# A change to a kernel

A Trainium2 kernel in Tile. Each change is traced through the code before it is run; then its result is given, and at the end why.

## The inputs

From the reference program:

~~~python
D_MODEL = 1024
BATCH = 1
SEQ = 256
DEPTH = 2
CHUNK = 64
Q_BLOCK = 128
ROPE_THETA = 10000.0
RMS_EPS = 1e-6
D_FF = 2816
DA_HEADS = 4
DA_HEAD_DIM = 64
DA_V_DIM = 2 * DA_HEAD_DIM
DA_WIDTH = DA_HEADS * DA_V_DIM
ML_HEADS = 4
ML_QK_DIM = 64
ML_V_DIM = 128
ML_WIDTH = ML_HEADS * ML_V_DIM
ML_CONV = 4
ML_QK_COLS = 2 * ML_HEADS * ML_QK_DIM
MIX_WIDTH = DA_WIDTH + ML_WIDTH
COLS = (DA_HEADS * 2 * DA_HEAD_DIM, DA_HEADS * 2 * DA_HEAD_DIM, DA_WIDTH,
        ML_QK_COLS, ML_WIDTH, ML_WIDTH, 2 * ML_HEADS)
SPLIT_IDX = tuple(int(s) for s in np.cumsum(COLS)[:-1])
IN_COLS = int(sum(COLS))
kernel_name = 'hybrid_diffattn_mlstm_macaron'
_drawn_inputs = setup_inputs
def setup_inputs(seed: int = 0) -> dict:
    key = jax.random.key(seed)
    ks = jax.random.split(key, 13)
    f32 = jnp.float32
    x = jax.random.normal(ks[0], (BATCH, SEQ, D_MODEL), f32)
    ffn_w_in = jax.random.normal(ks[1], (DEPTH, 2, D_MODEL, 2 * D_FF), f32) * D_MODEL ** -0.5
    ffn_w_out = jax.random.normal(ks[2], (DEPTH, 2, D_FF, D_MODEL), f32) * D_FF ** -0.5
    norm_gains = 1.0 + 0.05 * jax.random.normal(ks[3], (DEPTH, 6, D_MODEL), f32)
    mix_w_in = jax.random.normal(ks[4], (DEPTH, D_MODEL, IN_COLS), f32) * D_MODEL ** -0.5
    mix_w_out = jax.random.normal(ks[5], (DEPTH, MIX_WIDTH, D_MODEL), f32) * MIX_WIDTH ** -0.5
    da_lambda = 0.1 * jax.random.normal(ks[6], (DEPTH, 4, DA_HEAD_DIM), f32)
    da_subln_g = 1.0 + 0.05 * jax.random.normal(ks[7], (DEPTH, DA_V_DIM), f32)
    ml_conv_w = jax.random.normal(ks[8], (DEPTH, ML_CONV, ML_QK_COLS), f32) * ML_CONV ** -0.5
    ml_conv_b = 0.01 * jax.random.normal(ks[9], (DEPTH, ML_QK_COLS), f32)
    ml_gate_b = jnp.concatenate([
        0.1 * jax.random.normal(ks[10], (DEPTH, ML_HEADS), f32),
        jax.random.uniform(ks[11], (DEPTH, ML_HEADS), f32, minval=3.0, maxval=6.0)], axis=-1)
    ml_norm_g = 1.0 + 0.05 * jax.random.normal(ks[12], (DEPTH, ML_V_DIM), f32)
    return {'x': x, 'ffn_w_in': ffn_w_in, 'ffn_w_out': ffn_w_out, 'norm_gains': norm_gains,
            'mix_w_in': mix_w_in, 'mix_w_out': mix_w_out, 'da_lambda': da_lambda,
            'da_subln_g': da_subln_g, 'ml_conv_w': ml_conv_w, 'ml_conv_b': ml_conv_b,
            'ml_gate_b': ml_gate_b, 'ml_norm_g': ml_norm_g}
def setup_inputs(seed=0):
    import zlib
    import numpy as np
    out = dict(_drawn_inputs(seed))
    spreads = {}
    factors = {'ml_conv_b': 7.249}
    for name, (base, spread) in spreads.items():
        noise = np.random.default_rng([zlib.crc32(name.encode()), seed]).standard_normal(out[name].shape)
        drawn = base * np.exp(spread * noise) if base else spread * noise
        out[name] = __import__('jax').numpy.asarray(drawn.astype(out[name].dtype))
    for name, factor in factors.items():
        out[name] = (out[name] * factor).astype(out[name].dtype)
    return out
~~~

## The kernel

This version passes the check below. Parts that the changes do not touch are left out, as marked.

~~~python
import contextlib
import math
import numpy as np
import concourse.bass as bass
from concourse import mybir
F32 = mybir.dt.float32
F32R = mybir.dt.float32r
AF = mybir.ActivationFunctionType
ALU = mybir.AluOpType
AX = mybir.AxisListType
PSUM = bass.MemoryType.PSUM
P = 128
D = 1024
S = 256
NT = S // P
L = 2
DFF = 2816
NC_FF = DFF // 256
KT = D // P
CH = 64
# ... lines 21 to 26 stand in the diff
PIECES_MIX = 2 * len(MIX_GROUPS) + 4
PIECES_LAYER = 2 * PIECES_FFN + PIECES_MIX
C1 = (("wg", (L, KT, 8)), ("rope", (2, NT, 64)), ("convw", (L, 4, 4)), ("convb", (L, 4)),
      ("gda", (L,)), ("gml", (L,)), ("gateb", (L, 8)))
def _lam_init(l):
    return 0.8 - 0.6 * math.exp(-0.3 * l)
def _pack(inp):
# ... lines 34 to 39 left out
    def ffn(at, l, f):
# ... lines 41 to 46 left out
        for piece in order + [b[NC_FF - 1]]:
            w[at] = piece
            at += 1
    for l in range(L):
        at = l * PIECES_LAYER
        ffn(at, l, 0)
        at += PIECES_FFN
        for n, lo in enumerate(MIX_GROUPS):
# ... lines 55 to 71 left out
    rope = np.stack([np.concatenate([cos, cos], 1), np.concatenate([-sin, sin], 1)])
# ... lines 73 to 79 left out
    parts = {
        "wg": m_in[:, :, 3072:3080].reshape(L, KT, P, 8).transpose(2, 0, 1, 3),
        "rope": rope.reshape(2, NT, P, 64).transpose(2, 0, 1, 3),
        "convw": np.asarray(inp["ml_conv_w"]).reshape(L, 4, 4, P).transpose(3, 0, 2, 1),
        "convb": np.asarray(inp["ml_conv_b"]).reshape(L, 4, P).transpose(2, 0, 1),
        "gda": np.asarray(inp["da_subln_g"]).T,
        "gml": np.asarray(inp["ml_norm_g"]).T,
        "gateb": everywhere(inp["ml_gate_b"]),
    }
    arrays["c1"] = np.concatenate([parts[n].reshape(P, -1) for n, _ in C1], 1)
    arrays["mask"] = mask
    arrays["scan"] = np.ascontiguousarray(np.broadcast_to(scan.reshape(1, 512), (36, 512)))
    return arrays
class _Trunk:
    def __init__(self, tc, a, out, pools):
        self.tc, self.nc, self.a, self.out = tc, tc.nc, a, out
        self.const, self.wr, self.wl, self.wh, self.tr, self.k2, self.k4, self.ded, self.hp, self.sm, self.ps = pools
        self.piece_at = 0
        self.n = 0
        self.turns = []
        self.halves = 0
        self.lend = True
# ... lines 102 to 108 stand in the diff
        tag, bufs = self.TAGS.get(nm, ("k2", 4))
        return self.k2.tile(list(shape), dt, tag=tag, bufs=bufs, name=self.name(nm))
    def t4(self, nm, shape):
        return self.k4.tile(list(shape), F32, tag="k4", name=self.name(nm))
    def small(self, nm, shape, bufs=None):
        return self.sm.tile(list(shape), F32, tag=nm, name=self.name(nm))
    def junk_tile(self, n=512):
        return self.k2.tile([P, n], mybir.dt.bfloat16, tag="junk", bufs=2, name=self.name("junk"))
    def bank(self, tag, shape=(P, 512)):
        return self.ps.tile(list(shape), F32, tag=tag, name=self.name(tag))
    def bank_pin(self):
        return self.ps.tile([P, 512], F32, tag="pin", bufs=2, name=self.name("pin"))
    def bank_tr(self, shape=(P, 512)):
        return self.ps.tile(list(shape), F32, tag="ptr", bufs=2, name=self.name("ptr"))
    def bank_bk(self, shape=(P, 512)):
        return self.ps.tile(list(shape), F32, tag="bk", bufs=4, name=self.name("bk"))
    def constants(self):
        t = self.const.tile([P, P + L * 3 * KT], F32, name="c_0")
        self.nc.sync.dma_start(t, self.a["c0"])
        self.ident, self.gpre = t[:, 0:P], t[:, P:]
    def constants_mix(self):
# ... lines 130 to 132 left out
        at = 0
# ... lines 134 to 143 left out
        nc.gpsimd.tensor_scalar(self.gml, self.gml, 0.5, None, op0=ALU.mult)
        self.wgh = self.const.tile([P, L, KT, 8], F32R, name="c_wgh")
        self.wgl = self.const.tile([P, L, KT, 8], F32R, name="c_wgl")
        ia = nc.scalar.activation(self.wgh, self.wg, AF.Copy)
        iv = nc.vector.tensor_tensor(self.wgl, self.wg, self.wgh.bitcast(F32), op=ALU.subtract)
        mraw = self.t2("mraw", (P, P))
# ... lines 150 to 152 left out
        nc.scalar.activation(self.mask, mraw, AF.Copy)
        self.after(nc.scalar.activation(self.identr, self.ident, AF.Copy), [ia])
        lamv = self.t2("lamv", (P, L, 4, 64))
        self.after(nc.sync.dma_start(lamv.rearrange("p l a b -> p l (a b)"), a["lam"].partition_broadcast(P)), [self.load])
        prod = self.t2("lamp", (P, L, 2, 64))
        nc.vector.tensor_tensor(prod, lamv[:, :, 0::2, :], lamv[:, :, 1::2, :], op=ALU.mult)
        sums = self.const.tile([P, L, 2], F32, name="c_lams")
        nc.vector.tensor_reduce(sums, prod, axis=AX.X, op=ALU.add)
        self.lamsum = sums
        self.neglam = self.const.tile([P, L], F32, name="c_neglam")
        self.g2 = self.ded.tile([P, NT, 2, 2, 32], F32, name="g2")
        nc.gpsimd.memset(self.g2, 0.0)
# ... lines 165 to 182 stand in the diff
            self.tc.add_manual_dep(ins.ins, o.ins.name, mybir.DependencyInfo(
                mybir.DependencyClass.NoSync, mybir.DependencyReason.DATA), reason="turn")
    def table(self, name, last=None):
        self.loaded = self.nc.scalar.preload_act_table_set(name)
        self.after(self.loaded, self.users + ([last] if last else []))
        self.users = []
    def func(self, *args, **kw):
        i = self.nc.scalar.activation(*args, **kw)
        self.after(i, [self.loaded])
        self.users.append(i)
        return i
    def piece(self):
        parts = self.begin_piece()
        return [parts(), parts()]
    def begin_piece(self):
        nc, i = self.nc, self.piece_at
        self.piece_at += 1
        step = 1024
        if i in self.early:
            raw, step = self.early[i], 512
        else:
            raw = self.raw_tile(i)
            self.load = nc.sync.dma_start(raw.rearrange("p a b -> p (a b)"), self.a["w"][i])
        js = iter(range(2))
        def part():
            j = next(js)
            if self.lend and self.halves % 10 in (2, 5, 8):
                lo = self.k4.tile([P, 1024], F32R, tag="k4", name=f"wl_{i}_{j}")
                hi = self.k4.tile([P, 1024], F32R, tag="k4", name=f"wh_{i}_{j}")
            else:
                lo = self.wl.tile([P, 1024], F32R, tag="wl", name=f"wl_{i}_{j}")
                hi = self.wh.tile([P, 1024], F32R, tag="wh", name=f"wh_{i}_{j}")
            self.halves += 1
            turns = self.turns.pop(0) if self.turns else ()
            for c in range(0, 1024, step):
                cs = slice(c, c + step)
                ia = nc.scalar.activation(hi[:, cs], raw[:, j, cs], AF.Copy)
                self.cast = ia
                iv = nc.vector.tensor_tensor(lo[:, cs], raw[:, j, cs], hi[:, cs].bitcast(F32), op=ALU.subtract)
                for oa, ov in turns:
                    self.after(ia, [oa] if oa else [])
                    self.after(iv, [ov] if ov else [])
            return hi, lo
        return part
# ... lines 227 to 246 left out
        bank = self.bank_bk()
        for _ in range(n):
            self.nc.tensor.matmul(bank, self.zero[:, 0:P], self.zero, start=True, stop=True)
    @staticmethod
    def cols(piece, k):
        c = slice((k % 2) * 512, (k % 2) * 512 + 512)
        hi, lo = piece[k // 2]
        return hi[:, c], lo[:, c]
    def mm3(self, ps, xh, xl, wh, wl, start, stop):
        mm = self.nc.tensor.matmul
        mm(ps, xh, wh, start=start, stop=False)
        mm(ps, xh, wl, start=False, stop=False)
        mm(ps, xl, wh, start=False, stop=stop)
    def rsqrt(self, ss, width=1):
# ... lines 261 to 280 left out
        self.last = (ia, iv)
        return th, tl
    def rstd(self, t, after=None):
        ss = self.small("ss", (P, 2))
        for hf in range(2):
            ia = self.nc.scalar.activation(self.junk_tile(), self.x[t][:, hf * 512:hf * 512 + 512], AF.Square,
                                           scale=1.0 / 32, accum_out=ss[:, hf:hf + 1])
# ... lines 288 to 294 left out
    def load_gpost(self, gi):
        g = self.const.tile([P, D], F32, tag="gpost", bufs=1, name=self.name("gpost"))
        self.after(self.nc.sync.dma_start(g, self.a["gpost"][gi].partition_broadcast(P)), [self.load])
        return g
    def postnorm(self, t, po, g, half):
        nc, x = self.nc, self.x[t]
        ss = self.small("ssp", (P, 2))
        for hf in range(2):
            ia = nc.scalar.activation(self.junk_tile(), po[hf], AF.Square, scale=1.0 / (16 if half else 32),
                                      accum_out=ss[:, hf:hf + 1])
# ... lines 305 to 311 left out
    def run(self, phases):
        xT, r, last = [], [], []
# ... lines 314 to 318 left out
        for ph in range(phases):
# ... lines 320 to 323 left out
            for step in (self.ffn if half else self.mixer)(now, ph):
# ... lines 325 to 335 left out
                elif step == "next":
                    if ph + 1 < phases:
                        xT, r, last = [], [], []
# ... lines 339 to 359 left out
    def ffn_split(self, h):
# ... lines 361 to 364 left out
        hh = self.hp.tile([P, 2, P], F32R, tag="hh", name=self.name("hh"))
        hl = self.hp.tile([P, 2, P], F32R, tag="hl", name=self.name("hl"))
        nc.scalar.activation(hh, ptr, AF.Copy)
        nc.vector.tensor_tensor(hl, ptr, hh.bitcast(F32), op=ALU.subtract)
# ... lines 369 to 371 left out
    def ffn(self, pre, gi_post):
# ... lines 373 to 378 left out
        def out_part(c, t, h, wo):
            hh, hl = h[t]
# ... lines 381 to 385 left out
        if not xT:
            xT += [[], []]
            pins = [self.bank_bk() for _ in range(NT)]
            w0 = []
            with self.tc.manual_schedule(engines={mybir.EngineType.PE}):
                def products(t, kh, ks):
                    for k in ks:
                        if w0[kh][k // 2] is None:
                            w0[kh][k // 2] = parts[kh]()
                        xh, xl = xT[t][kh]
                        self.mm3(pins[t], xh[:, k, :], xl[:, k, :], *self.cols(w0[kh], k),
                                 start=kh == 0 and k == 0, stop=kh == 1 and k == 3)
# ... lines 398 to 415 left out
            begin = 1
        else:
# ... lines 418 to 443 left out
            begin = 2
        for c in range(begin, NC_FF):
            ws = [self.piece(), self.piece()]
# ... lines 447 to 450 left out
            pins = [self.bank_pin() for _ in range(NT)]
# ... lines 452 to 467 left out
        h[1] = self.ffn_evac(pins[1], r[1])
        for p in pend[1:]:
            out_part(p[0], 0, *p[1:])
        yield "done", po[0], g
        for p in pend[:-1]:
            out_part(p[0], 1, *p[1:])
        yield "next"
        out_part(pend[-1][0], 1, *pend[-1][1:])
        yield "done", po[1], g
    def mixer(self, pre, gi_post):
        m = _Mixer(self, pre, gi_post // 3)
        ws = [self.piece(), self.piece()]
        self.lend = False
        ws1 = [self.piece()]
        pins, pins1 = [self.bank_pin()], [self.bank_pin()]
        m.part(0, 0, pins[0], ws[0])
        m.part(0, 1, pins[0], ws[1])
        m.gate_part(0)
        m.conv_input(0, pins[0])
        yield "second"
# ... lines 488 to 538 stand in the diff
        def outp(t, part, hf):
            for k in range(4):
                yh, yl = m.yT[t][part]
                self.mm3(po[t][hf], yh[:, k, :], yl[:, k, :], *self.cols(ws[2 * part + k // 2], 2 * (k % 2) + hf),
                         start=part == 0 and k == 0, stop=part == 1 and k == 3)
        outp(0, 0, 0)
# ... lines 545 to 554 stand in the diff
        outp(1, 1, 1)
        yield "done", po[1], gpost
    def lambdas(self):
        nc = self.nc
        self.func(self.lamsum, self.lamsum, AF.Exp)
        for i in range(L):
            n = self.neglam[:, i:i + 1]
            nc.vector.tensor_tensor(n, self.lamsum[:, i, 1:2], self.lamsum[:, i, 0:1], op=ALU.subtract)
            nc.vector.tensor_scalar(n, n, -_lam_init(i), None, op0=ALU.add)
class _Mixer:
    def __init__(self, tr, pre, l):
# ... lines 566 to 610 stand in the diff
    def part_step(self, t, kh, k, pin, w):
        xh, xl = self.xT[t][kh]
        self.tr.mm3(pin, xh[:, k, :], xl[:, k, :], *self.tr.cols(w, k), start=kh == 0 and k == 0, stop=kh == 1 and k == 3)
    def transposed(self, a, tag="ptr"):
        ptr = self.tr.bank_tr((P, 4, P)) if tag == "ptr" else self.tr.bank_bk((P, 4, P))
        for b in range(4):
            self.T(ptr[:, b, :], a[:, b * P:(b + 1) * P], self.tr.ident)
        return ptr
    def hilo(self, ptr, gain):
        th = self.tr.tr.tile([P, 4, P], F32R, tag="th", name=self.tr.name("yh"))
        tl = self.tr.tr.tile([P, 4, P], F32R, tag="tl", name=self.tr.name("yl"))
        self.act(th, ptr, AF.Copy, scale=gain)
        self.stt(tl, ptr, gain, th.bitcast(F32), op0=ALU.mult, op1=ALU.subtract)
        return th, tl
    def conv_input(self, t, pin):
        tr = self.tr
# ... lines 627 to 656 stand in the diff
        if t == 0:
            self.pgt = tr.bank_bk((8, NT, P))
        for kt in range(KT):
            xh, xl = (v[:, kt % 4, :] for v in self.xT[t][kt // 4])
            wh, wl = tr.wgh[:, l, kt, :], tr.wgl[:, l, kt, :]
# ... lines 662 to 694 stand in the diff
        tt(u, ptg[:, 0, :], bc, op=ALU.subtract)
        self.act(tr.ul[0:4, :], u[0:4], AF.Copy)
        nc.vector.tensor_tensor_scan(cm, tr.scan[:, 1, :], u, 0.0, op0=ALU.add, op1=ALU.max)
        mp = self.mp = tr.small("mp", (36, 4))
        nc.vector.memset(mp[:, 0:1], 0.0)
# ... lines 700 to 705 stand in the diff
    def c4(ap):
        return ap.rearrange("p (c j) -> p c j", c=4)
# ... lines 708 to 717 stand in the diff
        self.eE.append(eE)
    def gate_decays(self):
        tr, tt, c4 = self.tr, self.tt, self.c4
        bc, u, M = (v[0:4] for v in (self.bc, self.u, self.M))
        ex = self.ex = tr.t4("ex", (4, 3, S))
        tt(c4(ex[:, 0, :]), self.mp[0:4].unsqueeze(2).broadcast_to([4, 4, CH]), c4(M), op=ALU.subtract)
        tt(c4(ex[:, 1, :]), c4(u), c4(M)[:, :, CH - 1:CH].broadcast_to([4, 4, CH]), op=ALU.subtract)
        self.stt(ex[:, 2, :], bc, -1.0, M, op0=ALU.mult, op1=ALU.subtract)
# ... lines 726 to 732 stand in the diff
        for pr in range(2):
            self.mm(pdb[:, pr, :], tr.hotp[:, pr, :], self.ex[:, 0, :], start=True, stop=True)
        ptn = tr.bank_bk((P, 2, NT, 4))
        for i in range(2):
            for t in range(NT):
# ... lines 738 to 746 stand in the diff
        self.kwn = []
        for t in range(NT):
            for pr in range(2):
                self.T(ptk[:, t, pr, :], self.kT[:, pr, t * P:(t + 1) * P], tr.ident)
        for t in range(NT):
            kw = tr.t2("kwn", (P, 4, 64))
# ... lines 753 to 765 stand in the diff
        a, b = tr.t2("ra"), tr.t2("rb")
        a8 = a.rearrange("p (g d) -> p g d", g=8)
        b8 = b.rearrange("p (g d) -> p g d", g=8)
        with tr.tc.high_priority():
            stt(a8, v, self.r[t], tr.rope[:, 0, t, :].unsqueeze(1).broadcast_to([P, 8, 64]),
# ... lines 771 to 778 stand in the diff
        if t == 0:
            self.qkT.append(self.tr.t4("qkT", (P, 4, S)))
        self.act(self.qkT[i][:, :, t * P:(t + 1) * P], self.transposed(self.rot[2 * i + t]), AF.Copy, scale=scale)
    def values_da(self, pin, t):
# ... lines 783 to 789 stand in the diff
        if h0 == 0:
            self.aT[t] = tr.t2(f"aT{t}", (P, t + 1, 4, P))
# ... lines 792 to 807 stand in the diff
            ts = [tr.t2("p", (P, 2, 2, nk)) for _ in range(nh // 2)]
            p = [ts[h // 2][:, h % 2] for h in range(nh)]
        self.p[t, h0] = p
        for h in range(nh):
            for c in range(2):
                tr.func(p[h][:, c, :], pcs[c][:, h, :], AF.Exp, bias=self.mx[:, c, h0 + h:h0 + h + 1],
                                accum_out=self.lsum[t][:, c, h0 + h:h0 + h + 1])
        if (t, h0) == (1, 2):
            tr.table("silu_and_others")
    def combine(self, t, h0):
        tr, nc, l = self.tr, self.tr.nc, self.l
        nk, nh = P * (t + 1), 4 // (t + 1)
        hs = slice(h0, h0 + nh)
        lsum, aT = self.lsum[t], self.aT[t]
        c1 = tr.small("c1", (P, nh))
        nc.vector.reciprocal(c1, lsum[:, 1, hs])
        self.stt(c1, c1, tr.neglam[:, l:l + 1], lsum[:, 0, hs], op0=ALU.mult, op1=ALU.mult)
        ptr = tr.bank_tr((P, t + 1, nh, P))
        for h in range(nh):
            p = self.p[t, h0][h]
            self.stt(p[:, 0, :], p[:, 1, :], c1[:, h:h + 1], p[:, 0, :], op0=ALU.mult, op1=ALU.add)
            for kt in range(t + 1):
                self.T(ptr[:, kt, h, :], p[:, 0, kt * P:(kt + 1) * P], tr.ident)
        self.act(aT[:, :, hs, :], ptr, AF.Copy)
    def attend(self, t):
        tr, l = self.tr, self.l
        po = tr.bank_bk((P, 4, P))
        for h in range(4):
            for kt in range(t + 1):
                self.mm(po[:, h, :], self.aT[t][:, kt, h, :], self.vd[:, kt, h * P:(h + 1) * P],
                        start=kt == 0, stop=kt == t)
        ss = tr.small("ssa", (P, 4))
        for h in range(4):
            self.act(tr.junk_tile(P), po[:, h, :], AF.Square, scale=2.0 ** -3.5, accum_out=ss[:, h:h + 1])
        l2 = tr.small("l2", (P, 4))
        self.tt(l2, self.lsum[t][:, 0, :], self.lsum[t][:, 0, :], op=ALU.mult)
        self.stt(ss, l2, EPS, ss, op0=ALU.mult, op1=ALU.add)
        sc = tr.rsqrt(ss, 4)
        y = tr.t2("y", (P, 4, P))
        self.tt(y, po, sc.unsqueeze(2).broadcast_to([P, 4, P]), op=ALU.mult)
        self.y[t] = y
    def attended(self, t):
        y = self.transposed(self.y[t].rearrange("p h e -> p (h e)"))
# ... lines 851 to 858 stand in the diff
        pd = tr.bank_bk((P, 2, P + 1))
        for pr in range(2):
            for hh in range(2):
                mm(pd[hh * 64:hh * 64 + 64, pr, :], self.kwn[t][rows, 2 * pr + hh, :], vx[rows, t, 2 * pr + hh, :],
                   start=True, stop=True)
        Cn = tr.small("C", (P, 2, P + 1), 3)
        if c == 0:
            nc.vector.tensor_copy(Cn, pd)
        else:
# ... lines 868 to 888 stand in the diff
        rh = tr.small("rhalf", (P, 1))
# ... lines 890 to 896 stand in the diff
        num = self.numerators(t)
# ... lines 898 to 921 stand in the diff
        def pool(name, bufs, **kw):
            return st.enter_context(tc.tile_pool(name=name, bufs=bufs, **kw))
        pools = (pool("const", 1), pool("wr", 3), pool("wl", 7), pool("wh", 7), pool("tr", 6), pool("k2", 10), pool("k4", 6),
                 pool("ded", 1), pool("hp", 4), pool("sm", 2), pool("ps", 1, space=PSUM))
        tr = _Trunk(tc, a, out, pools)
        tr.x = [tr.const.tile([P, D], F32, name=f"x{t}") for t in range(NT)]
        tr.early = {}
        tr.start()
        tr.users = []
        tr.table("silu_and_others")
        tr.half = tr.const.tile([P, 16], F32, name="c_half")
# ... lines 933 to 948 left out
~~~

## The check

Each version is built for the chip and then run in the instruction-level simulator with its race detector on. The run must end, and the outputs must be finite and agree with the reference within bounds. A version can fail by a data race, a semaphore race, a deadlock, NaN or inf, wrong values, a read of memory that it has not written, or a refusal by the build. The simulator fills memory that was never written with NaN and refuses most reads of bytes that still belong to an earlier tile. Tile gives a tile its slot at its first write; tiles of one tag take their slots in the order in which the code first writes them, while other ready work may be reordered; a deadlock over slots is found when the kernel is built. The race detector takes semaphore waits and drains, with what follows from them, as order. Queue order serves between TensorE's matmuls and transposes, except in the row-tile case below; on another engine it does not order a compute instruction's write after an earlier compute instruction's read, whatever the distance. It also counts as data races, when nothing orders them, two engines on one PSUM bank and 32-partition quadrant, reads included; two matmuls from different row tiles of one tiling mode into one bank and quadrant; and two Pool instructions in which different Q7 cores both read or both write the same 16 partitions, the cores being counted from each operand's start partition. A wait on an engine's compute instruction covers its earlier compute instructions. Most reads of SBUF or PSUM bytes last written under another tensor's name are refused, padding included.

## Change 1, to the kernel above

~~~diff
--- before.py
+++ after.py
@@ -21,6 +21,8 @@
 EPS = 1e-6
 BIG = -1.0e30
 DEFER = 3
+AHEAD = 0
+AT = (0, 1, 3, 5, 6, 8, 10, 12, 13, 14, 14, 15, 22, 25, 28, 30, 31, 37, 40, 42, 45, 49, 50, 51, 52, 54, 55, 57, 58, 61, 66, 70, 73, 77)
 WARM = 6
 PIECES_FFN = 3 * NC_FF
 MIX_GROUPS = (1536, 0, 512, 2048, 1024, 2560)
@@ -102,7 +104,7 @@
     def name(self, s):
         self.n += 1
         return f"{s}_{self.n}"
-    TAGS = {"kT": ("kT", 1), "kwn": ("kwn", 2), "aT0": ("aT0", 1), "aT1": ("aT1", 1)}
+    TAGS = {"kwn": ("kwn", 2), "aT0": ("aT0", 1), "aT1": ("aT1", 1)}
     for _n in ("nat", "ra", "rb", "tmp", "y", "so", "xg"):
         TAGS[_n] = ("ev", 4)
     def t2(self, nm, shape=(P, 512), dt=F32):
@@ -165,18 +167,17 @@
         self.ul = self.ded.tile([36, S], F32, name="ul")
         nc.gpsimd.memset(self.ul, 0.0)
         nc.gpsimd.memset(self.ul[32:36], 1.0)
-        self.md = self.ded.tile([36, 4, P], F32, name="md")
+        self.md = self.ded.tile([36, NT, 4, P], F32, name="md")
         nc.gpsimd.memset(self.md, 0.0)
-        nc.gpsimd.tensor_copy(self.md[0:4], self.ident[0:4, 0:4].unsqueeze(2).broadcast_to([4, 4, P]))
+        for t in range(NT):
+            nc.gpsimd.tensor_copy(self.md[0:4, t], self.ident[0:4, 0:4].unsqueeze(2).broadcast_to([4, 4, P]))
         self.hotp = self.const.tile([4, 2, P], F32, name="c_hotp")
         hot = self.ident[0:4, 0:4].unsqueeze(2).broadcast_to([4, 4, 64])
         self.after(nc.vector.tensor_copy(self.hotp.rearrange("p a (b d) -> p (a b) d", b=2), hot), [iv])
-        self.qz = self.ded.tile([P, 2, 2, S], F32, name="qz")
-        self.qd = self.ded.tile([P, 2, 2, S], F32, name="qd")
+        self.qk = self.ded.tile([P, 4, S], F32, name="qk")
+        self.qd = self.ded.tile([P, 2, S], F32, name="qd")
         self.vx = self.ded.tile([P, NT, 4, P + 1], F32, name="vx")
-        self.wt = self.ded.tile([P, 2, 512], F32, name="wt")
-        nc.gpsimd.memset(self.qz, 0.0)
-        nc.gpsimd.memset(self.qd, 0.0)
+        self.wt = self.ded.tile([P, NT, 2, 2, P], F32, name="wt")
         nc.gpsimd.memset(self.vx, 1.0)
     def after(self, ins, others):
         for o in others:
@@ -488,51 +489,11 @@
         m.part(0, 0, pins1[0], ws1[0])
         m.conv_input_t(0)
         pins.append(self.bank_pin())
+        ws1.append(self.piece())
         m.gate_part(1)
-        for k in range(8):
-            if k == 3:
-                m.gate_inputs()
-            m.part_step(1, k // 4, k % 4, pins[1], ws[k // 4])
-        m.conv_input(1, pins[1])
-        def products():
-            ws1.append(self.piece())
-            pins1.append(self.bank_pin())
-            m.evacs.append([])
-            for k in range(4):
-                m.part_step(0, 1, k, pins1[0], ws1[1])
-                if k < 3:
-                    yield
-            m.rope(pins1[0], 0)
-            yield
-            for k in range(8):
-                m.part_step(1, k // 4, k % 4, pins1[1], ws1[k // 4])
-                if k < 7:
-                    yield
-            m.rope(pins1[1], 1)
-            yield
-            for evac in (m.rope, m.values_ml, m.values_da, m.output_gate):
-                self.turns = [[], m.evacs[-2], m.evacs[-2], m.evacs[-2]]
-                w = [self.piece(), self.piece()]
-                m.evacs.append([])
-                pins = [self.bank_pin() for _ in range(NT)]
-                for kh in range(2):
-                    for t in range(NT):
-                        for k in range(4):
-                            m.part_step(t, kh, k, pins[t], w[kh])
-                            if k == 3 and kh == 1:
-                                evac(pins[t], t)
-                            yield
-        steps = products()
-        done = 0
-        for at, stage in m.stages():
-            for _ in range(at - done):
-                next(steps)
-            done = max(done, at)
-            stage()
-            if stage == m.state_end:
-                gpost = self.load_gpost(gi_post)
-        for _ in steps:
-            pass
+        gpost = []
+        m.traverse(self, pins[1], ws, pins1, ws1, lambda: gpost.append(self.load_gpost(gi_post)))
+        gpost = gpost[0]
         self.lend = True
         ws = [self.piece() for _ in range(4)]
         po = [[self.bank_bk() for _ in range(2)] for _ in range(NT)]
@@ -545,10 +506,10 @@
         m.outputs_ml(0)
         outp(0, 0, 1)
         outp(0, 1, 0)
+        m.outputs_ml(1)
         outp(0, 1, 1)
         yield "done", po[0], gpost
         outp(1, 0, 0)
-        m.outputs_ml(1)
         outp(1, 0, 1)
         yield "next"
         outp(1, 1, 0)
@@ -566,45 +527,98 @@
         self.tr, self.l = tr, l
         self.xT, self.r = pre
         self.yT = [[None, None] for _ in range(NT)]
-        self.evacs = []
+        self.conved = None
         self.rot, self.qkT, self.so, self.C, self.p = [], [], [], [None], {}
         self.aT, self.lsum, self.hn, self.y = [None] * NT, [None] * NT, [None] * NT, [None] * NT
         nc = tr.nc
         self.T, self.mm, self.act = nc.tensor.transpose, nc.tensor.matmul, nc.scalar.activation
         self.stt, self.tt = nc.vector.scalar_tensor_tensor, nc.vector.tensor_tensor
         self.ts = nc.vector.tensor_scalar
+    def traverse(self, tr, pin, ws, pins1, ws1, load_gpost):
+        steps = [(lambda k=k: self.part_step(1, k // 4, k % 4, pin, ws[k // 4])) for k in range(8)]
+        late = {8: [lambda: self.conv_input(1, pin)]}
+        def group(evac, pieces, pins, skip=()):
+            for kh in range(2):
+                for t in range(NT):
+                    for k in range(4):
+                        if (kh, t) not in skip:
+                            steps.append(lambda t=t, kh=kh, k=k: self.part_step(t, kh, k, pins(t), pieces[kh]))
+                    if kh == 1:
+                        late.setdefault(len(steps), []).append(lambda t=t: evac(pins(t), t))
+        def new_bank():
+            banks = {}
+            def get(t):
+                if t not in banks:
+                    banks[t] = tr.bank_pin()
+                return banks[t]
+            return get
+        b1 = {0: pins1[0]}
+        def pin1(t):
+            if t not in b1:
+                b1[t] = tr.bank_pin()
+            return b1[t]
+        group(self.rope, ws1, pin1, skip=((0, 0),))
+        casts = []
+        for evac in (self.rope, self.values_ml, self.values_da, self.output_gate):
+            at = len(steps)
+            pieces = [[None, None], [None, None]]
+            for kh in range(2):
+                begin = []
+                for j in range(2):
+                    def cast(kh=kh, j=j, pieces=pieces, begin=begin):
+                        if not begin:
+                            begin.append(tr.begin_piece())
+                        pieces[kh][j] = begin[0]()
+                    casts.append((at + 8 * kh + 2 * j, cast))
+            group(evac, pieces, new_bank())
+        stages = {}
+        for at, stage in self.stages():
+            stages.setdefault(at, []).append(stage)
+        stages.setdefault(50, []).append(load_gpost)
+        for s in range(len(steps) + 1):
+            while casts and casts[0][0] <= s + AHEAD:
+                casts.pop(0)[1]()
+            for f in late.get(s, []) + stages.get(s, []):
+                f()
+            if s < len(steps):
+                steps[s]()
     def stages(self):
-        return (
-            (0, self.gate_rows),
-            (2, lambda: self.conv_input_t(1)),
-            (2, self.conv),
-            (7, lambda: self.gate_exps(0)),
-            (9, lambda: self.gate_exps(1)),
-            (9, self.gate_decays),
-            (10, lambda: self.roped(0, 0, 0.125)),
-            (17, lambda: self.intra_weights(0)),
-            (18, lambda: self.intra_weights(1)),
-            (18, lambda: self.roped(0, 1, 0.125)),
-            (20, self.weighted_qk),
-            (29, lambda: self.roped(1, 0, 1.0)),
-            (32, lambda: self.scores(0, 0)),
-            (34, lambda: self.roped(1, 1, 1.0)),
-            (37, lambda: self.scores(1, 0)),
-            (41, lambda: self.combine(0, 0)),
-            (42, lambda: self.scores(1, 2)),
-            (43, lambda: self.state(0)),
-            (44, lambda: self.state(1)),
-            (46, lambda: self.combine(1, 0)),
-            (47, lambda: self.state(2)),
-            (48, self.state_end),
-            (50, lambda: self.combine(1, 2)),
-            (51, lambda: self.normed_ml(0)),
-            (54, lambda: self.normed_ml(1)),
-            (58, lambda: self.attend(0)),
-            (62, lambda: self.attend(1)),
-            (65, lambda: self.attended(0)),
-            (69, lambda: self.attended(1)),
-        )
+        return zip(AT, (
+            self.gate_copy,
+            self.gate_inputs,
+            self.gate_logs,
+            self.gate_log_f,
+            self.gate_rows,
+            self.gate_chain,
+            lambda: self.conv_input_t(1),
+            lambda: self.conv((2, 3)),
+            lambda: self.gate_exps(0),
+            lambda: self.gate_exps(1),
+            self.gate_decays,
+            lambda: self.conv((0, 1)),
+            lambda: self.roped(0, 0, 0.125),
+            self.conv_silu,
+            self.intra_weights,
+            lambda: self.roped(0, 1, 0.125),
+            self.weighted_qk,
+            lambda: self.roped(1, 0, 1.0),
+            lambda: self.scores(0, 0),
+            lambda: self.roped(1, 1, 1.0),
+            lambda: self.scores(1, 0),
+            lambda: self.combine(0, 0),
+            lambda: self.scores(1, 2),
+            lambda: self.state(0),
+            lambda: self.state(1),
+            lambda: self.combine(1, 0),
+            lambda: self.normed_ml(0),
+            lambda: self.state(2),
+            lambda: self.combine(1, 2),
+            lambda: self.normed_ml(1),
+            lambda: self.attend(0),
+            lambda: self.attend(1),
+            lambda: self.attended(0),
+            lambda: self.attended(1),
+        ))
     def part(self, t, kh, pin, w):
         for k in range(4):
             self.part_step(t, kh, k, pin, w)
@@ -627,30 +641,27 @@
         if t == 0:
             self.xpad = tr.t4("xpad", (P, 4, S + 3))
             tr.nc.gpsimd.memset(self.xpad[:, :, 0:3], 0.0)
-            self.evacs.append([])
         nat = tr.t2("nat")
         with tr.tc.high_priority():
-            self.evacs[-1].append((self.act(nat, pin, AF.Copy, scale=self.r[t]), None))
+            self.act(nat, pin, AF.Copy, scale=self.r[t])
         self.nat = nat
     def conv_input_t(self, t):
         self.act(self.xpad[:, :, 3 + t * P:3 + (t + 1) * P], self.transposed(self.nat), AF.Copy)
-    def conv(self):
+    def conv(self, blocks):
         tr, l = self.tr, self.l
-        conv = tr.t4("conv", (P, 4, S))
-        for b in range(4):
+        if self.conved is None:
+            self.conved = tr.t4("conv", (P, 4, S))
+        conv = self.conved
+        for b in blocks:
             self.act(conv[:, b, :], self.xpad[:, b, 0:S], AF.Identity, scale=tr.convw[:, l, b, 0:1],
                      bias=tr.convb[:, l, b:b + 1])
             for j in range(1, 4):
                 self.stt(conv[:, b, :], self.xpad[:, b, j:j + S], tr.convw[:, l, b, j:j + 1], conv[:, b, :],
                          op0=ALU.mult, op1=ALU.add)
-        self.conved = conv
     def conv_silu(self):
         tr, conv = self.tr, self.conved
-        self.kT = tr.t2("kT", (P, 2, S))
-        tr.func(self.kT, conv[:, 2:4, :], AF.Silu)
-        for hh in range(2):
-            rows = slice(hh * 64, hh * 64 + 64)
-            tr.func(tr.qz[rows, :, hh, :], conv[rows, 0:2, :], AF.Silu)
+        tr.func(tr.qk, conv, AF.Silu)
+        self.q, self.kT = tr.qk[:, 0:2, :], tr.qk[:, 2:4, :]
         tr.table("exp_and_others")
     def gate_part(self, t):
         tr, l, mm = self.tr, self.l, self.mm
@@ -662,33 +673,38 @@
             mm(self.pgt[:, t, :], wh, xh, start=kt == 0, stop=False)
             mm(self.pgt[:, t, :], wh, xl, start=False, stop=False)
             mm(self.pgt[:, t, :], wl, xh, start=False, stop=kt == KT - 1)
+    def gate_copy(self):
+        self.gT = self.tr.t2("gT", (8, NT, P))
+        self.tr.table("natural_log_exp_and_others", self.act(self.gT, self.pgt, AF.Copy))
     def gate_inputs(self):
-        tr, l = self.tr, self.l
-        gT = tr.t2("gT", (8, NT, P))
-        tr.table("natural_log_exp_and_others", self.act(gT, self.pgt, AF.Copy))
+        tr, l, gT = self.tr, self.l, self.gT
         pg = tr.bank_bk((P, NT, 8))
         self.gn = tr.small("gn", (P, NT, 8))
         for t in range(NT):
             self.T(pg[:, t, :], gT[:, t, :], tr.ident[0:8, 0:8])
         for t in range(NT):
             self.stt(self.gn[:, t, :], pg[:, t, :], self.r[t], tr.gateb[:, l, :], op0=ALU.mult, op1=ALU.add)
-        gn, g2 = self.gn, tr.g2
-        lg = tr.small("lg", (P, NT, 4))
+        for a in range(2):
+            tr.nc.gpsimd.tensor_copy(tr.g2[:, :, 0, a, 0:4], self.gn[:, :, 0:4])
+    def gate_logs(self):
+        tr, gn = self.tr, self.gn
+        lg = self.lg = tr.small("lg", (P, NT, 4))
         self.stt(lg, gn[:, :, 4:8], -1.0, gn[:, :, 4:8], op0=ALU.mult, op1=ALU.min)
         tr.func(lg, lg, AF.Exp)
         tr.func(lg, lg, AF.Ln, bias=1.0)
-        for a in range(2):
-            tr.nc.gpsimd.tensor_copy(g2[:, :, 0, a, 0:4], gn[:, :, 0:4])
-            self.stt(g2[:, :, 1, a, 0:4], gn[:, :, 4:8], 0.0, lg, op0=ALU.min, op1=ALU.subtract)
         if self.l == 0:
             tr.lambdas()
+    def gate_log_f(self):
+        for a in range(2):
+            self.stt(self.tr.g2[:, :, 1, a, 0:4], self.gn[:, :, 4:8], 0.0, self.lg, op0=ALU.min, op1=ALU.subtract)
     def gate_rows(self):
-        tr, nc, stt, tt, T = self.tr, self.tr.nc, self.stt, self.tt, self.T
-        g2 = tr.g2
-        ptg = tr.bank_bk((36, 2, S))
+        tr, T, g2 = self.tr, self.T, self.tr.g2
+        ptg = self.ptg = tr.bank_bk((36, 2, S))
         for i in (1, 0):
             for t in range(NT):
                 T(ptg[:, i, t * P:(t + 1) * P], g2[:, t, i].rearrange("p a b -> p (a b)")[:, 0:36], tr.ident)
+    def gate_chain(self):
+        tr, nc, stt, tt, ptg = self.tr, self.tr.nc, self.stt, self.tt, self.ptg
         gt = tr.t4("gt", (36, 4, S))
         bc, u, cm, M = (gt[:, i, :] for i in range(4))
         nc.vector.tensor_tensor_scan(bc, tr.scan[:, 0, :], ptg[:, 1, :], 0.0, op0=ALU.mult, op1=ALU.add)
@@ -700,6 +716,9 @@
         nc.vector.tensor_tensor_scan(mp[:, 1:4], self.c4(cm)[:, 0:3, CH - 1], self.c4(bc)[:, 0:3, CH - 1], 0.0,
                                      op0=ALU.max, op1=ALU.add)
         tt(self.c4(M), self.c4(cm), mp.unsqueeze(2).broadcast_to([36, 4, CH]), op=ALU.max)
+        for t in range(NT):
+            stt(tr.md[32:36, t], M[32:36, t * P:(t + 1) * P].unsqueeze(1).broadcast_to([4, 4, P]), -1.0,
+                             tr.ident[32:36, 32:36].unsqueeze(2).broadcast_to([4, 4, P]), op0=ALU.mult, op1=ALU.mult)
         self.bc, self.u, self.M = bc, u, M
         self.eE = []
     @staticmethod
@@ -708,10 +727,8 @@
     def gate_exps(self, t):
         tr = self.tr
         cols = slice(t * P, t * P + P)
-        self.stt(tr.md[32:36], self.M[32:36, cols].unsqueeze(1).broadcast_to([4, 4, P]), -1.0,
-                 tr.ident[32:36, 32:36].unsqueeze(2).broadcast_to([4, 4, P]), op0=ALU.mult, op1=ALU.mult)
         pe = tr.bank_bk()
-        self.mm(pe, tr.ul[:, cols], tr.md.rearrange("p h j -> p (h j)"), start=True, stop=False)
+        self.mm(pe, tr.ul[:, cols], tr.md[:, t].rearrange("p h j -> p (h j)"), start=True, stop=False)
         self.mm(pe, tr.identr, tr.mask.unsqueeze(1).broadcast_to([P, 4, P]), start=False, stop=True)
         eE = tr.t2("eE")
         tr.func(eE, pe, AF.Exp)
@@ -726,7 +743,6 @@
         tr.func(ex, ex, AF.Exp)
         tr.table("silu_and_others")
         tr.nc.vector.memset(ex[:, 0, 0:CH], 0.0)
-        self.conv_silu()
     def weighted_qk(self):
         tr, nc = self.tr, self.tr.nc
         pdb = tr.bank_bk((P, 2, S))
@@ -738,9 +754,7 @@
                 self.T(ptn[:, i, t, :], self.ex[:, 1 + i, t * P:(t + 1) * P], tr.ident[0:4, 0:4])
         self.wem = tr.small("wem", (P, 2, NT, 4))
         nc.vector.tensor_copy(self.wem, ptn)
-        for hh in range(2):
-            rows = slice(hh * 64, hh * 64 + 64)
-            self.stt(tr.qd[rows, :, hh, :], tr.qz[rows, :, hh, :], 0.125, pdb[rows], op0=ALU.mult, op1=ALU.mult)
+        self.stt(tr.qd, self.q, 0.125, pdb, op0=ALU.mult, op1=ALU.mult)
         self.dcy = tr.small("dcy", (P, 2, 4))
         nc.vector.tensor_copy(self.dcy, pdb.rearrange("p a (c j) -> p a c j", c=4)[:, :, :, CH - 1])
         ptk = tr.bank_bk((P, NT, 2, P))
@@ -753,13 +767,19 @@
             self.tt(kw, ptk[:, t].rearrange("p a (h d) -> p (a h) d", h=2),
                     self.wem[:, 0, t, :].unsqueeze(2).broadcast_to([P, 4, 64]), op=ALU.mult)
             self.kwn.append(kw)
-    def intra_weights(self, t):
+    def intra_weights(self):
         tr, mm = self.tr, self.mm
-        cols = slice(t * P, t * P + P)
-        pss = tr.bank_bk((P, 4, P))
-        for pr in range(2):
-            mm(pss[:, 2 * pr:2 * pr + 2, :], self.kT[:, pr, cols], tr.qz[:, pr, :, cols], start=True, stop=True)
-        self.stt(tr.wt[:, t, :], pss.rearrange("p h j -> p (h j)"), 0.125, self.eE[t], op0=ALU.mult, op1=ALU.mult)
+        pss = [tr.bank_bk((P, NT, 2, P)) for _ in range(2)]
+        for t in range(NT):
+            cols = slice(t * P, t * P + P)
+            for pr in range(2):
+                for hh in range(2):
+                    rows = slice(hh * 64, hh * 64 + 64)
+                    mm(pss[hh][:, t, pr, :], self.kT[rows, pr, cols], self.q[rows, pr, cols], start=True, stop=True)
+        for t in range(NT):
+            for hh in range(2):
+                eE = self.eE[t].rearrange("p (a b j) -> p a b j", a=2, b=2)
+                self.stt(tr.wt[:, t, :, hh, :], pss[hh][:, t], 0.125, eE[:, :, hh, :], op0=ALU.mult, op1=ALU.mult)
     def rope(self, pin, t):
         tr, stt = self.tr, self.stt
         v = pin.rearrange("p (g d) -> p g d", g=8)
@@ -771,8 +791,7 @@
                 op0=ALU.mult, op1=ALU.mult)
             for lo, hi in ((0, 32), (32, 0)):
                 sn = tr.rope[:, 1, t, lo:lo + 32].unsqueeze(1).broadcast_to([P, 8, 32])
-                last = stt(b8[:, :, lo:lo + 32], v[:, :, hi:hi + 32], self.r[t], sn, op0=ALU.mult, op1=ALU.mult)
-            self.evacs[-1].append((None, last))
+                stt(b8[:, :, lo:lo + 32], v[:, :, hi:hi + 32], self.r[t], sn, op0=ALU.mult, op1=ALU.mult)
             self.tt(a, a, b, op=ALU.add)
         self.rot.append(a)
     def roped(self, i, t, scale):
@@ -783,7 +802,7 @@
         if t == 0:
             self.vd = self.tr.t4("vd", (P, NT, 512))
         with self.tr.tc.high_priority():
-            self.evacs[-1].append((self.act(self.vd[:, t, :], pin, AF.Copy, scale=self.r[t]), None))
+            self.act(self.vd[:, t, :], pin, AF.Copy, scale=self.r[t])
     def scores(self, t, h0):
         tr, nc = self.tr, self.tr.nc
         nk, nh = P * (t + 1), 4 // (t + 1)
@@ -792,16 +811,15 @@
             self.mx = tr.small("mx", (P, 2, 4))
             self.lsum[t] = tr.small("lsum", (P, 2, 4))
         hs = slice(h0, h0 + nh)
-        pcs = []
+        pcs = [tr.bank_bk((P, nh, nk)) for _ in range(2)]
+        for h in range(nh):
+            for c in range(2):
+                rows = slice(c * 64, c * 64 + 64)
+                self.mm(pcs[c][:, h, :], self.qkT[0][rows, h0 + h, t * P:(t + 1) * P],
+                        self.qkT[1][rows, h0 + h, 0:nk], start=True, stop=True)
         for c in range(2):
-            rows = slice(c * 64, c * 64 + 64)
-            pc = tr.bank_bk((P, nh, nk))
-            for h in range(nh):
-                self.mm(pc[:, h, :], self.qkT[0][rows, h0 + h, t * P:(t + 1) * P], self.qkT[1][rows, h0 + h, 0:nk],
-                        start=True, stop=True)
-            nc.vector.memset(pc[0:64, :, nk - 64:nk], BIG)
-            nc.vector.tensor_reduce(self.mx[:, c, hs], pc, axis=AX.X, op=ALU.max, negate=True)
-            pcs.append(pc)
+            nc.vector.memset(pcs[c][0:64, :, nk - 64:nk], BIG)
+            nc.vector.tensor_reduce(self.mx[:, c, hs], pcs[c], axis=AX.X, op=ALU.max, negate=True)
         if t:
             p = [tr.t2("p", (P, 2, nk)) for _ in range(nh)]
         else:
@@ -851,8 +869,8 @@
         self.yT[t][0] = self.hilo(y, self.tr.gda[:, self.l:self.l + 1])
     def values_ml(self, pin, t):
         with self.tr.tc.high_priority():
-            self.evacs[-1].append((self.act(self.tr.vx[:, t, :, 0:P], pin.rearrange("p (h e) -> p h e", h=4),
-                                            AF.Copy, scale=self.r[t]), None))
+            self.act(self.tr.vx[:, t, :, 0:P], pin.rearrange("p (h e) -> p h e", h=4),
+                                            AF.Copy, scale=self.r[t])
     def state(self, c):
         tr, nc, mm, vx, C = self.tr, self.tr.nc, self.mm, self.tr.vx, self.C
         t, rows = c // 2, slice((c % 2) * 64, (c % 2) * 64 + 64)
@@ -868,21 +886,19 @@
             for pr in range(2):
                 self.stt(Cn[:, pr, :], C[c][:, pr, :], self.dcy[:, pr, c:c + 1], pd[:, pr, :], op0=ALU.mult, op1=ALU.add)
         C.append(Cn)
-    def state_end(self):
-        pass
     def numerators(self, t):
         tr, mm, vx, C = self.tr, self.mm, self.tr.vx, self.C
         num = [tr.bank_bk((P, 2, P + 1)) for _ in range(2)]
         for pr in range(2):
             for hh in range(2):
-                h = 2 * pr + hh
-                mm(num[pr][:, hh, :], tr.wt[:, t, h * P:(h + 1) * P], vx[:, t, h, :], start=True, stop=False)
+                rows, out = slice(hh * 64, hh * 64 + 64), num[hh][:, pr, :]
+                mm(out, tr.wt[:, t, pr, hh, :], vx[:, t, 2 * pr + hh, :], start=True, stop=False)
                 if t == 0:
-                    mm(num[pr][:, hh, :], tr.qd[:, pr, hh, 0:P], C[1][:, pr, :], start=False, stop=True)
+                    mm(out, tr.qd[rows, pr, 0:P], C[1][rows, pr, :], start=False, stop=True)
                 else:
                     for c in (2, 3):
-                        mm(num[pr][(c - 2) * 64:(c - 1) * 64, hh, :], tr.qd[:, pr, hh, c * CH:(c + 1) * CH],
-                           C[c][:, pr, :], start=False, stop=True)
+                        mm(out[(c - 2) * 64:(c - 1) * 64], tr.qd[rows, pr, c * CH:(c + 1) * CH], C[c][rows, pr, :],
+                           start=False, stop=True)
         return num
     def output_gate(self, pin, t):
         tr = self.tr
@@ -890,7 +906,8 @@
         self.ts(rh, self.r[t], 0.5, None, op0=ALU.mult)
         so = tr.t2("so", (P, 4, P))
         with tr.tc.high_priority():
-            self.evacs[-1].append((tr.func(so.rearrange("p h e -> p (h e)"), pin, AF.Tanh, scale=rh), None))
+            tr.func(so.rearrange("p h e -> p (h e)"), pin, AF.Tanh, scale=rh)
+        self.stt(so, so, 1.0, self.hn[t], op0=ALU.add, op1=ALU.mult)
         self.so.append(so)
     def normed_ml(self, t):
         tr, act, tt = self.tr, self.act, self.tt
@@ -898,24 +915,21 @@
         ss = tr.small("ssm", (P, 4))
         dm = tr.small("dm", (P, 4))
         for h in range(4):
-            act(tr.junk_tile(P), num[h // 2][:, h % 2, 0:P], AF.Square, scale=2.0 ** -3.5, accum_out=ss[:, h:h + 1])
-        for pr in range(2):
-            act(dm[:, 2 * pr:2 * pr + 2], num[pr][:, :, P], AF.Abs)
+            act(tr.junk_tile(P), num[h % 2][:, h // 2, 0:P], AF.Square, scale=2.0 ** -3.5, accum_out=ss[:, h:h + 1])
+        for hh in range(2):
+            act(dm[:, hh::2], num[hh][:, :, P], AF.Abs)
         tt(dm, dm, self.wem[:, 1, t, :], op=ALU.max)
         tt(dm, dm, dm, op=ALU.mult)
         self.stt(ss, dm, EPS, ss, op0=ALU.mult, op1=ALU.add)
         self.ts(ss, ss, 1e-37, 1e37, op0=ALU.max, op1=ALU.min)
         sc = tr.rsqrt(ss, 4)
         y = tr.t2("hn", (P, 4, P))
-        for pr in range(2):
-            tt(y[:, 2 * pr:2 * pr + 2, :], num[pr][:, :, 0:P],
-               sc[:, 2 * pr:2 * pr + 2].unsqueeze(2).broadcast_to([P, 2, P]), op=ALU.mult)
+        for hh in range(2):
+            tt(y[:, hh::2, :], num[hh][:, :, 0:P], sc[:, hh::2].unsqueeze(2).broadcast_to([P, 2, P]), op=ALU.mult)
         self.hn[t] = y
     def outputs_ml(self, t):
-        tr, l = self.tr, self.l
-        y = tr.t2("y", (P, 4, P))
-        self.stt(y, self.so[t], 1.0, self.hn[t], op0=ALU.add, op1=ALU.mult)
-        self.yT[t][1] = self.hilo(self.transposed(y.rearrange("p h e -> p (h e)")), tr.gml[:, l:l + 1])
+        y = self.transposed(self.so[t].rearrange("p h e -> p (h e)"))
+        self.yT[t][1] = self.hilo(y, self.tr.gml[:, self.l:self.l + 1])
 def _trunk(tc, a, out, phases=3 * L):
     nc = tc.nc
     with contextlib.ExitStack() as st:
~~~

### Trace

1. Hunks in order.
 - Constants: `AHEAD = 0` and a 34-entry `AT`.
 - `TAGS`: the `kT` tag goes.
 - Setup: `md` becomes [36,2,4,128]; `qz` gives way to `qk` [P,4,256]; `qd` becomes [P,2,256]; `wt` becomes [P,2,2,2,128]. Two memsets go.
 - `mixer`: `ws1.append(self.piece())` comes earlier, and `traverse` replaces the generator. In the tail, `outputs_ml(1)` comes earlier.
 - `_Mixer`: new `traverse` and `stages`, split gate stages, `conv` in two halves, and one Silu for q and k.
 - `md` is filled in `gate_chain`; `intra_weights`, `numerators` and `normed_ml` regroup PSUM by `hh`; `scores` issues both `c` banks interleaved; `output_gate` takes over the product with `hn`; `evacs` disappears.

2. Schedule arithmetic. `AT` has 34 entries and the tuple has 34 stages, so `zip` drops none.
 - Steps 0–7 are the first group's t=1.
 - The `ws1` group skips (0,0): t=1 kh=0 is 8–11, t=0 kh=1 is 12–15 (rope at 16), and t=1 kh=1 is 16–19 (rope at 20).
 - Four groups of 16 follow: K 20–35 (evacuations 32, 36), ML values 36–51 (48, 52), DA values 52–67 (64, 68) and gate 68–83 (80, 84).
 - The loop reaches `s = 84`, so the last evacuation runs.

3. Does any stage read a Python value or tile before it exists?
 - `roped` at 22, 30, 37, 42 follows ropes at 16, 20, 32, 36.
 - `state(0)` at 51 and `state(1)` at 52 follow vx t=0 at 48; `state(2)` at 57 follows vx t=1 at 52.
 - `normed_ml(0)` at 55 needs C[1]; `normed_ml(1)` at 61 needs C[2] and C[3], appended at 52 and 57.
 - `attend` at 66 and 70 follows vd at 64 and 68. `output_gate` at 80 and 84 reads `self.hn[t]`, set at 55 and 61.
 - Both `conv` halves (12, 15) precede `conv_silu` at 25, which precedes `intra_weights` at 28.

4. Weight pieces. Casts fall at `at + 8*kh + 2*j`: for K, at 20, 22, 28, 30. Step 20 uses half 0 and step 22 uses half 1, and casts run first within a trip. The closures bind `kh`, `j`, `pieces` and `begin` as defaults. Pieces are taken 2+1+1+8+4 = 16, in the old order, equal to `PIECES_MIX` = 12+4.

5. Can the earlier `ws1.append` lock the `wl`/`wh` tags? `ws` and `ws1` make eight halves against seven slots, with some of `ws` possibly lent to k4. If an eighth is needed it waits for `ws[0]`'s first half, whose last readers are steps 0 and 1. Those steps need `ws` halves written earlier and `pins[1]`, whose bank follows `conv_input(0)`. The waiting cast feeds steps 14–15 or 18–19, so no cycle forms.

6. Pin banks, two slots. `pins[1]` takes the slot of `pins[0]`. The t=1 `ws1` bank is first written at step 8, after `conv_input(1, pin)` in `late[8]`. K t=0 at 20 follows the rope at 16, and K t=1 at 24 follows the rope at 20. Each writer has a freeing evacuation before it in code.

7. Tag k2, four slots: gT, eE0, eE1, two `p` (40), two `p` (45), two `p` (50), hn0 (55), hn1 (61). gT is finished at stage 1 and both eE at 28. The pair at 50 needs `combine(0,0)` at 49; hn0 and hn1 need `combine(1,0)` at 54. After that hn0 holds its slot to 80 and hn1 to 84, with no further k2 request printed in between. Tag k4 keeps its order xpad, gt, conv, ex, qkT, qkT, vd. In ev, ra0 and ra1 are transposed at 22 and 30, before ra2 at 32. `so` now needs no extra `y` in the tail.

8. Tag bk, four banks. `pgt` ends at `gate_copy`; `pg` at stage 1; `ptg` spans 6 to 8; two `pe`; two `pss`; then three in `weighted_qk`; score pairs; one per state; pairs in `numerators`. Each consumer comes in the same or a close stage. `num` at 55 is freed by writing hn0, which needs step 7's `combine(1,0)`, and that uses `ptr` banks. The tail's four `po` banks coexist with transposes on `ptr`, so moving `outputs_ml(1)` takes no bk bank. For `th`, the two late yT tiles take slots whose xT reads end by step 83.

9. Row tiles are the sharpest new matter. `intra_weights` now contracts 64 rows at partition 0 or 64 with `mm(pss[hh][:, t, pr, :], self.kT[rows, pr, cols], ...)`. Do both row tiles meet in one bank? `pss[hh]` has 2·2·128 = 512 floats, a full bank, and depends on `hh` alone. `scores` likewise has `pcs[c]` for row half `c`. When a bank passes on, its earlier reader lies between the two writers.

10. `numerators`: `out = num[hh][:, pr, :]` first gets the K=128 product with `start=True`, then `tr.qd[rows, pr, 0:P]` against `C[1][rows, pr, :]`. Bank `num[0]` sees only the lower 64-row tile and `num[1]` only the upper. The K=128 instruction is a different tiling mode, and the Trainium skill says that MATMULs start and complete in program order; the conflict named is between row tiles of one mode. For t=1, C[2] and C[3] go to output halves 0–63 and 64–127, on top of bits already set.

11. Does a second `start=True` in a bank destroy a sum? As the Trainium skill states, a first matmul clears the written bits of the whole bank on its quadrants, not the data. In `num[0]` the order is pr=0 start, pr=0 accumulate, then pr=1 start. The pr=0 group is complete by then and its data stays.

12. Values. Rows `hh`, block `pr` of q, k, qd and C all mean head 2·pr+hh; `pdb` through `hotp` uses the same mapping. Dropping the zero padding and contracting only `rows` gives the same sum. `wt[:, t, :, hh, :]` takes `eE[:, :, hh, :]` with a=pr, b=hh, and eE is head-major. `normed_ml` reads `num[h % 2][:, h // 2]`, and `dm[:, hh::2]` and `y[:, hh::2, :]` place heads hh and hh+2. `(tanh+1)*hn` merely moves.

13. Unwritten bytes after the lost memsets? `tr.func(tr.qk, conv, AF.Silu)` writes all of qk; the `stt` writes all of qd; four `stt` write all of wt. `md` is zeroed, with rows 0–3 copied and 32–35 filled for both t before `gate_exps`.

14. Tables and operands. The natural-log set covers Exp and Ln at 3 and the eE exponentials at 13–14; silu is loaded in `gate_decays`, Silu runs at 25, then the exp set is loaded for scores. Every new VectorE instruction has at most one PSUM tensor: qd has `pdb`, wt has `pss`, `so` has none. GpSimd touches only SBUF. Each md `stt` has all operands at partition 32.

15. Space: md +2 KiB, qd −2 KiB, kT's slot −2 KiB, and qk and wt equal in size to what they replace. Removing `evacs` removes only NoSync ordering edges; data waits on the evacuated pins remain from tile accesses.

16. Weighing: no failure is found. The riskiest new access is the 64-row accumulation into `num[hh]`, closed by `rows, out = slice(hh * 64, hh * 64 + 64), num[hh][:, pr, :]`. Remaining doubt lies in slot scheduling and in unprinted lines. The forecast is that this version passes.

Verdict before the run: it passes the check (chance of passing: 82 in 100).

### Result

The version passed the check.

## Why change 1 passed

A near version failed with a data race:

~~~text
PsumBankConflict: PSUM bank conflict (core 0): PE WRITE(bk_241_2068) and the earlier PE WRITE(bk_241_2068) both use PSUM bank 3, partitions 0-31, and nothing orders them: the earlier instruction is PE instruction #1077 and engine PE is only synchronized with PE instructions through #1048. PSUM collision: two Tensor Engine matmuls from different row tiles (stationary operands at SBUF partitions 0 and 64, tiling mode 64x128) write the same PSUM bank quadrant (partitions 0-127 and 0-127) without ordering. The PE array runs different row tiles of one tiling mode concurrently; on trn2 this is NRT error 1004 (PSUM_COLLISION) at 4 or more fp32 columns per matmul and silently wrong sums at 1-2 colum [cut]
~~~

From that version to this one (the hunks that bear on the fault; 6 others are left out):

~~~diff
--- before.py
+++ after.py
@@ -769,12 +768,17 @@
                     self.wem[:, 0, t, :].unsqueeze(2).broadcast_to([P, 4, 64]), op=ALU.mult)
             self.kwn.append(kw)
-    def intra_weights(self, t):
+    def intra_weights(self):
         tr, mm = self.tr, self.mm
-        cols = slice(t * P, t * P + P)
-        pss = tr.bank_bk((P, 4, P))
-        for h in range(4):
-            rows = slice(h % 2 * 64, h % 2 * 64 + 64)
-            mm(pss[:, h, :], self.kT[rows, h // 2, cols], self.q[rows, h // 2, cols], start=True, stop=True)
-        self.stt(tr.wt[:, t, :], pss.rearrange("p h j -> p (h j)"), 0.125, self.eE[t], op0=ALU.mult, op1=ALU.mult)
+        pss = [tr.bank_bk((P, NT, 2, P)) for _ in range(2)]
+        for t in range(NT):
+            cols = slice(t * P, t * P + P)
+            for pr in range(2):
+                for hh in range(2):
+                    rows = slice(hh * 64, hh * 64 + 64)
+                    mm(pss[hh][:, t, pr, :], self.kT[rows, pr, cols], self.q[rows, pr, cols], start=True, stop=True)
+        for t in range(NT):
+            for hh in range(2):
+                eE = self.eE[t].rearrange("p (a b j) -> p a b j", a=2, b=2)
+                self.stt(tr.wt[:, t, :, hh, :], pss[hh][:, t], 0.125, eE[:, :, hh, :], op0=ALU.mult, op1=ALU.mult)
     def rope(self, pin, t):
         tr, stt = self.tr, self.stt
@@ -889,12 +892,12 @@
         for pr in range(2):
             for hh in range(2):
-                h, rows = 2 * pr + hh, slice(hh * 64, hh * 64 + 64)
-                mm(num[pr][:, hh, :], tr.wt[:, t, h * P:(h + 1) * P], vx[:, t, h, :], start=True, stop=False)
+                rows, out = slice(hh * 64, hh * 64 + 64), num[hh][:, pr, :]
+                mm(out, tr.wt[:, t, pr, hh, :], vx[:, t, 2 * pr + hh, :], start=True, stop=False)
                 if t == 0:
-                    mm(num[pr][:, hh, :], tr.qd[rows, pr, 0:P], C[1][rows, pr, :], start=False, stop=True)
+                    mm(out, tr.qd[rows, pr, 0:P], C[1][rows, pr, :], start=False, stop=True)
                 else:
                     for c in (2, 3):
-                        mm(num[pr][(c - 2) * 64:(c - 1) * 64, hh, :], tr.qd[rows, pr, c * CH:(c + 1) * CH],
-                           C[c][rows, pr, :], start=False, stop=True)
+                        mm(out[(c - 2) * 64:(c - 1) * 64], tr.qd[rows, pr, c * CH:(c + 1) * CH], C[c][rows, pr, :],
+                           start=False, stop=True)
         return num
     def output_gate(self, pin, t):
~~~

The place where it could most easily have broken is the move to 64-row contractions. Without the zero-padded `qz` and `qd`, q, k and C are sliced by `rows`, so stationary operands start at SBUF partition 0 or 64. These are two row tiles of one tiling mode, which the PE array may run concurrently.

What keeps it right is that each bank takes 64-row products from one row half only: `mm(pss[hh][:, t, pr, :], self.kT[rows, pr, cols], ...)` and `out = ... num[hh][:, pr, :]`.

The near version took one `pss = tr.bank_bk((P, 4, P))` and alternated `rows = slice(h % 2 * 64, ...)` into it. Its message reports two PE writes to one `bk` tile, stationary at 0 and 64, mode 64x128, each over partitions 0-127. It names no line. In the lines shown this loop writes so, and so does the `t == 0` branch of the near version's `numerators`, which mixed both halves in `num[pr]`. The passing version splits both by row half; whether the second alone would fail is not run.

The deciding rule, that different row tiles of one mode may not write one bank and quadrant unordered, is in the message and in the Trainium skill on PSUM. The kernel before the change avoided it with K=128 contractions over `tr.qz` and `tr.qd`. Its `scores` already had one bank per half.

The trace in hindsight. The forecast was right. Steps 9 and 10 decided it: "depends on `hh` alone", and each `num` bank sees a single 64-row tile. Recounted: 34 `AT` entries and 34 stages; last evacuation at 84; 16 pieces; `pss` 2·2·128 = 512 floats; `md` +2 KiB, `qd` and `kT` −2 KiB each.

Step 5's eighth half depends on `self.halves`, whose value there needs left-out lines; step 8's remark on `th` slots also leans on left-out lines. The pass settles for the build that slots do not deadlock, and for the simulator that no race is seen. No chip run is shown.

To carry over. When zero-padded full-height contractions become 64-row slices, list for every PSUM bank the start partitions of the stationary operands written into it. Within one tiling mode, one bank and quadrant should receive only one row tile unless something orders the writes.
